# A change to a kernel

A Trainium2 kernel in Tile for eight cores. Each change is traced through the code before it is run; then its result is given, and at the end why.

## The inputs

From the reference program:

~~~python
D_MODEL = 1024
BATCH = 1
SEQ = 256
DEPTH = 2
GRID_W = 64
CTX_LEN = 256
HEAD_DIM = 64
AXIS_DIM = HEAD_DIM // 2
ROPE_THETA = 10000.0
A_HEADS = 6
A_KV = 2
A_GROUP = A_HEADS // A_KV
C_HEADS = 6
C_KV = 2
C_GROUP = C_HEADS // C_KV
POOL_GROUPS = 4
POOL_CH = 64
POOL_WIDTH = POOL_GROUPS * POOL_CH
POOL_WINDOWS = (2, 4, 8, 16)
WINDOW = 128
Q_BLOCK = 128
BAND = Q_BLOCK + 2 * WINDOW
D_FF = 4 * D_MODEL
N_BRANCH = 3
A_QW = A_HEADS * HEAD_DIM
A_KVW = A_KV * HEAD_DIM
C_QW = C_HEADS * HEAD_DIM
C_KVW = C_KV * HEAD_DIM
IN_SPLITS = (A_QW, A_KVW, A_KVW, C_QW, C_KVW, C_KVW, POOL_WIDTH, D_MODEL, D_MODEL, D_MODEL)
IN_WIDTH = A_QW + 2 * A_KVW + C_QW + 2 * C_KVW + POOL_WIDTH + N_BRANCH * D_MODEL
EPS = 1e-6
NEG = -1e30
kernel_name = "hybrid_prefix_gqa_pool_window_block"
_drawn_inputs = setup_float32
def setup_float32(seed: int = 0) -> dict:
    key = jax.random.key(0)
    ks = jax.random.split(key, 24)
    f32 = jnp.float32
    nrm = lambda k, shp, s: jax.random.normal(k, shp, f32) * s
    return {
        "x": nrm(ks[0], (BATCH, SEQ, D_MODEL), 1.0),
        "c": nrm(ks[1], (BATCH, D_MODEL), 1.0),
        "ctx": nrm(ks[2], (BATCH, CTX_LEN, D_MODEL), 1.0),
        "c_ctx": nrm(ks[3], (D_MODEL,), 1.0),
        "w_ada": nrm(ks[4], (DEPTH, D_MODEL, 6 * D_MODEL), 0.5 * D_MODEL ** -0.5),
        "b_ada": nrm(ks[5], (DEPTH, 6 * D_MODEL), 0.02),
        "norm1": 1.0 + nrm(ks[6], (DEPTH, D_MODEL), 0.1),
        "norm2": 1.0 + nrm(ks[7], (DEPTH, D_MODEL), 0.1),
        "w_in": nrm(ks[8], (DEPTH, D_MODEL, IN_WIDTH), D_MODEL ** -0.5),
        "q_norm_a": 1.0 + nrm(ks[9], (DEPTH, HEAD_DIM), 0.1),
        "k_norm_a": 1.0 + nrm(ks[10], (DEPTH, HEAD_DIM), 0.1),
        "q_norm_c": 1.0 + nrm(ks[11], (DEPTH, HEAD_DIM), 0.1),
        "k_norm_c": 1.0 + nrm(ks[12], (DEPTH, HEAD_DIM), 0.1),
        "sink_c": nrm(ks[13], (DEPTH, C_HEADS), 0.5),
        "w_pool": nrm(ks[14], (DEPTH, POOL_GROUPS, POOL_CH, POOL_CH), POOL_CH ** -0.5),
        "pool_scale": 1.0 + nrm(ks[15], (DEPTH, POOL_WIDTH), 0.1),
        "w_br_a": nrm(ks[16], (DEPTH, A_QW, D_MODEL), A_QW ** -0.5),
        "w_br_b": nrm(ks[17], (DEPTH, POOL_WIDTH, D_MODEL), POOL_WIDTH ** -0.5),
        "w_br_c": nrm(ks[18], (DEPTH, C_QW, D_MODEL), C_QW ** -0.5),
        "w_out": nrm(ks[19], (DEPTH, D_MODEL, D_MODEL), D_MODEL ** -0.5),
        "w_mlp1": nrm(ks[20], (DEPTH, D_MODEL, D_FF), D_MODEL ** -0.5),
        "w_mlp2": nrm(ks[21], (DEPTH, D_FF, D_MODEL), D_FF ** -0.5),
    }
def setup_float32(seed=0):
    import zlib
    import numpy as np
    out = dict(_drawn_inputs(seed))
    spreads = {}
    factors = {'ctx': 3.212,
     'q_norm_a': 8.0,
     'k_norm_a': 8.0,
     'q_norm_c': 8.0,
     'k_norm_c': 8.0,
     'sink_c': 8.0,
     'pool_scale': 2.729}
    for name, (base, spread) in spreads.items():
        noise = np.random.default_rng([zlib.crc32(name.encode()), seed]).standard_normal(out[name].shape)
        drawn = base * np.exp(spread * noise) if base else spread * noise
        out[name] = __import__('jax').numpy.asarray(drawn.astype(out[name].dtype))
    for name, factor in factors.items():
        out[name] = (out[name] * factor).astype(out[name].dtype)
    return out
def setup_inputs():
    return {k: jnp.asarray(v).astype(jnp.bfloat16) for k, v in setup_float32(0).items()}
~~~

## The kernel

This version passes the check below. Parts that the changes do not touch are left out, as marked.

~~~python
import numpy as np
import ml_dtypes
import concourse.bass as bass
from concourse import mybir
A = mybir.ActivationFunctionType
O = mybir.AluOpType
BF = mybir.dt.bfloat16
F32 = mybir.dt.float32
I32 = mybir.dt.int32
AX = mybir.AxisListType.X
ALL = ("core_a", "core_b", "hbm")
EPS = 1e-6
GROUPS = [list(range(8))]
_END = object()
# ... lines 15 to 29 left out
NB = 128 + 256
def _tables():
    tf = np.zeros((8, 128, NF), np.float32)
    tb = np.zeros((8, 128, NB), np.float32)
# ... lines 34 to 39 left out
    for pid in range(8):
# ... lines 41 to 62 left out
        for j, b in enumerate((half, 1 - half)):
            tb[pid, :, 128 + j * 128:256 + j * 128] = Pm[b * BLK:(b + 1) * BLK]
    return tf, tb.astype(ml_dtypes.bfloat16)
def kernel(tc, ins, outs):
    with tc.sbuf_pool(name="sb", bufs=1) as sb, tc.sbuf_pool(name="wk", bufs=2) as wk, \
            tc.psum_pool(name="ps", bufs=7) as ps:
        _Kernel(tc, ins, outs, sb, wk, ps).run()
class _Kernel:
    def __init__(self, tc, ins, outs, sb, wk, ps):
        self.tc, self.nc, self.ins, self.outs = tc, tc.nc, ins, outs
        self.sb, self.wk, self.ps = sb, wk, ps
        self.n = 0
        self.loads = []
    def t(self, shape, dt, name):
        self.n += 1
        return self.sb.tile(shape, dt, name=f"{name}_{self.n}", tag=f"{name}_{self.n}")
    def w(self, shape, dt, tag):
        self.n += 1
        if tag in SINGLE or tag[:-1] in SINGLE:
            return self.sb.tile(shape, dt, name=f"{tag}_{self.n}", tag=tag)
        return self.wk.tile(shape, dt, name=f"{tag}_{self.n}", tag=tag)
    def p(self, cols=512, dt=F32):
        self.n += 1
        return self.ps.tile([128, cols], dt, name=f"ps_{self.n}", tag="b")
    def load(self, out, in_, window=2):
        i = self.nc.sync.dma_start(out=out, in_=in_)
        if len(self.loads) >= window:
            self.tc.add_manual_dep(
                i.ins, self.loads[-window].ins.name,
                mybir.DependencyInfo(mybir.DependencyClass.Sync, mybir.DependencyReason.DATA),
# ... lines 93 to 118 stand in the diff
        tfd, tbd = nc.inline_tensor(tf, name="tabf"), nc.inline_tensor(tb, name="tabb")
        idd = nc.inline_tensor(np.eye(128).astype(ml_dtypes.bfloat16), name="ident")
        self.xin = []
        for s in range(2):
            self.xin.append(self.sb.tile([128, 2, 1024], BF, name="xin%d" % s, tag="xh%d" % s))
# ... lines 124 to 129 left out
        self.idb = self.id[:]
        z = self.t([128, 1], F32, "actw")
        nc.scalar.activation(z[:], self.ones32[:, 0:1], A.Tanh)
        xv = ins["x"][0].rearrange("(b p) f -> p b f", p=128)
        for b in range(2):
            self.load(self.xin[0][:, b], xv[:, b], 8)
        pid = nc.sync.partition_id()
        self.pid = pid
        self.wadaA = self.t([128, 8, 256], BF, "wadaA")
        wa = ins["w_ada"][:, :, :].rearrange("l (k p) n -> l p k n", p=128)
        self.load(self.wadaA[:], wa[0][:, :, bass.ds(pid * 256, 256)], 8)
# ... lines 141 to 146 left out
        self.load(self.tf[:], tfd[bass.ds(pid, 1)].rearrange("o p n -> p (o n)"), 8)
        self.W = [dict(), dict()]
        self.gn = self.t([128, 4, 2, 64], BF, "gn")
        for j, nm in enumerate(("q_norm_a", "q_norm_c", "k_norm_a", "k_norm_c")):
            q.dma_start(out=self.gn[:, j], in_=ins[nm][:, :].unsqueeze(0).to_broadcast([128, 2, 64]))
        self.load_wq(0, 8)
        self.load(self.xin[1][:], ins["ctx"][0].rearrange("(b p) f -> p b f", p=128), 8)
        self.tb = self.t([128, NB], BF, "tb")
# ... lines 155 to 157 left out
    def load_wq(self, l, window=1):
        ins, pid, W = self.ins, self.pid, self.W[l]
# ... lines 160 to 167 left out
        self.load(wq[:, :, 320:384], wi[:, :, bass.ds(grp * 64 + 1280, 64)], window)
    def load_wg(self, l, window=1):
        ins, pid, W = self.ins, self.pid, self.W[l]
        wi = ins["w_in"][l].rearrange("(k p) n -> p k n", p=128)
        wg = W["g"] = self.t([128, 3, 8, 128], BF, "wg")
        for j, b in enumerate((0, 2, 1)):
            self.load(wg[:, j], wi[:, :, bass.ds(pid * 128 + 1536 + 1024 * b, 128)], window)
    def load_small(self):
        nc, ins = self.nc, self.ins
        pid = self.pid
        kv, grp = (pid // 2) % 2, pid // 2
# ... lines 179 to 181 left out
        with nc.allow_non_contiguous_dma("small"):
            self.load(self.sink[:], ins["sink_c"][:, bass.ds(kv * 3, 3)].unsqueeze(0).to_broadcast([128, 2, 3]), 8)
            for l in range(2):
                self.load(self.wpool[:, l, :], ins["w_pool"][l, bass.ds(grp, 1)].rearrange("o c d -> (o c) d"), 8)
                self.load(self.psc[64:128, l:l + 1], ins["pool_scale"][l, bass.ds(grp * 64, 64)].unsqueeze(1), 8)
        self.xown = []
        for nm in ("x", "ctx"):
            xo = self.t([128, 2, 128], BF, "xo")
            self.load(xo[:], ins[nm][0].rearrange("(b p) f -> p b f", p=128)[:, :, bass.ds(pid * 128, 128)], 8)
            self.xown.append(xo)
    def load_br(self, l, window=1):
        ins, W = self.ins, self.W[l]
        w01 = W["b01"] = self.t([128, 2, 2, 128], BF, "wb01")
        w2 = W["b2"] = self.t([128, 4, 128], BF, "wb2")
        for br, nm in enumerate(("w_br_a", "w_br_c")):
            v = ins[nm][l].rearrange("(kv r) n -> r kv n", r=192)
            self.load(w01[:, br], v[0:128], window)
            self.load(w2[0:64, br * 2:br * 2 + 2], v[128:192], window)
        wb = W["bb"] = self.t([128, 4, 128], BF, "wbb")
# ... lines 201 to 215 stand in the diff
            w1 = self.t([128, 8, 512], BF, "w1")
            w2 = self.t([128, 4, 1024], BF, "w2")
        else:
            big = self.sb.tile([128, 8192], BF, name="wmlp1", tag="big")
            w1 = big[:, 0:4096].rearrange("p (k n) -> p k n", k=8)
            w2 = big[:, 4096:8192].rearrange("p (k n) -> p k n", k=4)
        W["1"], W["2"] = w1, w2
        v = ins["w_mlp1"][l].rearrange("(k p) n -> p k n", p=128)
        for h in range(2):
            self.load(w1[:, h * 4:h * 4 + 4], v[:, h * 4:h * 4 + 4], window)
        v = ins["w_mlp2"][l].rearrange("(k p) n -> p k n", p=128)
        for h in range(2):
            self.load(w2[:, h * 2:h * 2 + 2], v[:, h * 2:h * 2 + 2], window)
    def gather(self, dst, src, pat="R p f -> S p R f", rearrange=None):
        cc = self.cc
        sem = cc.sems[self.sem_i]
        self.sem_i += 1
        if rearrange:
            inc = cc.remote_dma_broadcast_einops(dst, src, remote_sem=sem, rearrange=rearrange)
        else:
            inc = cc.remote_dma_broadcast_einops(dst, src, remote_sem=sem, repeat=pat)
        cc.wait_inc(sem, inc, acquire=[dst])
    def ada_cond(self):
        nc = self.nc
        V, S, T = nc.vector, nc.scalar, nc.tensor
        pt = self.p(1024, BF)
        T.transpose(pt[:, 0:16], self.crow[:], self.idb[0:16, 0:16])
        th = self.t([128, 16], F32, "th")
        S.activation(th[:], pt[:, 0:16], A.Tanh, scale=0.5)
        cs = self.t([128, 16], F32, "cs")
        V.scalar_tensor_tensor(cs[:], th[:], 1.0, pt[:, 0:16], O.add, O.mult)
        self.cT = self.t([128, 16], BF, "cT")
        V.tensor_scalar(self.cT[:], cs[:], 0.5, None, O.mult)
    def ada_setup(self):
        V, T = self.nc.vector, self.nc.tensor
# ... lines 251 to 256 left out
        ma = self.nc.scalar.activation(mA[:], pa[:, 0:4], A.Copy)
# ... lines 258 to 260 left out
        self.gather(self.eA[:], mA[:])
    def ada_vec(self):
        V, T = self.nc.vector, self.nc.tensor
        pr = self.p(1024, BF)
# ... lines 265 to 280 stand in the diff
        V.tensor_tensor(tmp[:], self.vec[:, 96:128].rearrange("p (i r) -> p i r", r=8),
                        self.tf[:, 264:272].unsqueeze(1).to_broadcast([128, 4, 8]), O.mult)
        V.reduce_sum(self.nw[:], tmp[:], axis=AX)
# ... lines 284 to 291 stand in the diff
        o = self.t([128, 12], F32, "own")
        tmp = self.t([128, 12, 8], F32, "owntmp")
        i0 = k0 // 8
        src = self.ada[l][:].rearrange("p (i r v) -> p i v r", i=6, r=8)
        oh = self.tf[:, 264:272].unsqueeze(1).unsqueeze(1).to_broadcast([128, 6 - i0, 2, 8])
        tv = tmp[:].rearrange("p (i v) r -> p i v r", i=6)[:, i0:]
        V.tensor_tensor(tv, src[:, i0:], oh, O.mult)
        V.reduce_sum(o[:, 2 * i0:12], tmp[:, 2 * i0:12, :], axis=AX)
        nw = self.nw
        g1h = self.g1h[l] = self.t([128, 2], F32, "g1h")
        V.tensor_scalar(g1h[:], o[:, 4:6], 0.5, None, O.mult)
        gs = self.gsc2[l] = self.t([128, 2], F32, "gs2")
        V.tensor_scalar(gs[:], o[:, 8:10], 1.0, nw[:, 2 + l:3 + l], O.add, O.mult)
        self.g2[l] = o[:, 10:12]
        keys = [("sh2_%d" % l, 3)]
        if l == 1:
            gs = self.gsc1[1] = self.t([128, 2], F32, "gs1")
            V.tensor_scalar(gs[:], o[:, 2:4], 1.0, nw[:, 1:2], O.add, O.mult)
            keys.append(("sh1_1", 0))
        for key, i in keys:
            sb = self.shb[key] = self.t([128, 16], BF, "shb")
            V.tensor_copy(sb[:], self.ada[l][:, i * 16:(i + 1) * 16])
    def head_tables(self, l):
        V = self.nc.gpsimd
        if l == 0:
            self.g5, self.ts, self.tx, self.nsk, self.snk = [], [], [], [], []
        g = self.t([128, 2, 64], F32, "g5")
# ... lines 319 to 322 left out
        ts = self.t([128, 5, 64], F32, "ts")
        tx = self.t([128, 5, 64], F32, "tx")
        cos = self.tf[:, 0:128].rearrange("p (b d) -> p b d", b=2)
        sin = self.tf[:, 128:256].rearrange("p (b d) -> p b d", b=2)
        for a, n, i, b in ((0, 3, 0, 0), (3, 2, 1, 2)):
            c = cos[:, 0:1].to_broadcast([128, 3, 64]) if b == 0 else cos
            w = g[:, i:i + 1].to_broadcast([128, n, 64])
            V.tensor_tensor(ts[:, a:a + n], w, c, O.mult)
            for e in range(2):
                sn = sin[:, 0:1, e::2].to_broadcast([128, 3, 32]) if b == 0 else sin[:, :, e::2]
                V.tensor_tensor(tx[:, a:a + n, e::2], w[:, :, 1 - e::2], sn, O.mult)
        self.g5.append(g)
        self.ts.append(ts)
        self.tx.append(tx)
    def head_tables2(self):
        V = self.nc.vector
        self.nsk, self.snk = [], []
        for l in range(2):
# ... lines 341 to 344 left out
            self.snk.append(sk)
            self.nsk.append(nk)
        self.pscf = self.t([128, 2], F32, "pscf")
        V.tensor_copy(self.pscf[64:128, :], self.psc[64:128, :])
    def h0_norm(self, s):
        V, S, T = self.nc.vector, self.nc.scalar, self.nc.tensor
        xt = self.xin[s]
        ss = self.t([128, 2], F32, "ss0")
        V.scalar_tensor_tensor(self.junk2[:], xt[:, 0], 1.0, xt[:, 0], O.mult, O.mult, accum_out=ss[:, 0:1])
        S.activation(self.junk[:], xt[:, 1], A.Square, accum_out=ss[:, 1:2])
        yield
        v = self.t([128, 2], F32, "v0")
        V.tensor_scalar(v[:], ss[:], KAPPA / 1024, KAPPA * EPS, O.mult, O.add)
        rs = self.rsqrt(v[:], [128, 2], "r0")
        for h in range(2):
            a = slice(h * 512, h * 512 + 512)
# ... lines 361 to 375 stand in the diff
        po = self.p(1024, BF)
        for b in range(2):
            T.transpose(po[:, b * 128:(b + 1) * 128], self.xown[s][:, b], self.idb)
        xo = self.t([128, 256], F32, "res")
        S.activation(xo[:], po[:, 0:256], A.Copy)
        self.res[s] = xo
    def ada0(self):
        V = self.nc.vector
        a = self.t([128, 16, 2], F32, "ada0")
        V.tensor_tensor(a[:].rearrange("p (r j) v -> p r j v", r=8),
                        self.eA[:].rearrange("p r (j v) -> p r j v", v=2),
                        self.vec[:, 0:16].rearrange("p (r j) -> p r j", r=8).unsqueeze(3).to_broadcast([128, 8, 2, 2]),
                        O.add)
        g = self.t([128, 8, 2], F32, "gsc0")
# ... lines 390 to 405 stand in the diff
        pb = self.p()
        for k in range(8):
            col = s * 1 + 2 * k
            T.matmul(pb[:, 0:c1 - c0], lhsT=sh[:, col:col + 1].to_broadcast([128, 128]),
                     rhs=self.W[l]["q"][:, k, c0:c1], start=(k == 0), stop=(k == 7))
        b = self.t([128, c1 - c0], F32, "brow")
        S.activation(b[:], pb[:, 0:c1 - c0], A.Copy)
        return b
    def proj(self, l, h, kv_only=False):
        T = self.nc.tensor
        W = self.W[l]["q"]
        za, zb = self.p(), self.p()
        if kv_only:
            for b, z in ((0, za), (1, zb)):
# ... lines 420 to 422 left out
        else:
            for k in range(8):
                T.matmul(za[:, 0:384], lhsT=h[:, k, bass.ds(self.off_m, 128)], rhs=W[:, k, :],
                         start=(k == 0), stop=(k == 7))
            for k in range(8):
                T.matmul(zb[:, 0:192], lhsT=h[:, k, bass.ds(self.off_o, 128)], rhs=W[:, k, 192:384],
                         start=(k == 0), stop=(k == 7))
        return za, zb
    def heads(self, l, s, za, zb, out, rs=None, brow=None, kv_only=False):
        nc = self.nc
        V, S, T = nc.vector, nc.scalar, nc.tensor
        c = "xc"[s]
        n0 = 3 if kv_only else 0
        nu = 64 if kv_only else 128
        vu = self.t([128, 2, 128], BF, "vu")
        out["vu"] = vu
# ... lines 439 to 445 stand in the diff
            r0 = 0 if kv_only else 2
            b0 = 0 if kv_only else 192
            w = 64 if kv_only else 256
            V.scalar_tensor_tensor(z5[:, n0:4].rearrange("p h d -> p (h d)"), za[:, 0:w], rs[:, r0:r0 + 1],
                                   brow[:, 0:w] if not kv_only else brow[:, 0:64], O.mult, O.add)
            V.scalar_tensor_tensor(z5[:, 4], zb[:, 0:64], rs[:, r0 + 1:r0 + 2], brow[:, b0:b0 + 64], O.mult, O.add)
            zm, zk1 = z5[:, 0:4].rearrange("p h d -> p (h d)"), z5[:, 4]
        if kv_only and rs is not None:
            zm = z5[:, 0:4].rearrange("p h d -> p (h d)")
# ... lines 455 to 526 stand in the diff
            V.tensor_scalar(sc[:, 1], rq[:, 0:3], -0.125, None, O.mult)
            out["sc"] = sc
        for b, z in ((0, za), (1, zb)):
            o0 = (256 if b == 0 else 64) if not kv_only else 64
            if rs is None:
                S.activation(vu[:, b, 0:nu], z[:, o0:o0 + nu], A.Copy)
            else:
                r0 = 0 if kv_only else 2
# ... lines 535 to 540 stand in the diff
        pg = [self.p(), self.p()]
        dst = [pg[0][:, 0:256], pg[0][:, 256:512], pg[1][:, 0:256]]
        for j in range(3):
            for k in range(8):
                T.matmul(dst[j], lhsT=W[:, j, k, :], rhs=h[:, k, 0:256], start=(k == 0), stop=(k == 7))
        return pg
    def gate_act(self, pg, g):
        S = self.nc.scalar
        S.activation(g[:, 0:2], pg[0][:].rearrange("p (j t) -> p j t", j=2), A.Tanh, scale=0.5)
        S.activation(g[:, 2], pg[1][:, 0:256], A.Tanh, scale=0.5)
    def gate_bias(self, l, s):
        T, V = self.nc.tensor, self.nc.vector
        W = self.W[l]["g"]
        sh = self.shb["sh1_%d" % l]
        pb = self.p()
        for j in range(3):
            for k in range(8):
                T.matmul(pb[:, j:j + 1], lhsT=W[:, j, k, :], rhs=sh[:, 2 * k + s:2 * k + s + 1],
                         start=(k == 0), stop=(k == 7))
        bb = self.t([128, 3], F32, "gbias")
        V.tensor_scalar(bb[:], pb[:, 0:3], 0.5, None, O.mult)
        return bb
    def gate_act1(self, pg, g, rsb, bb):
        V, S = self.nc.vector, self.nc.scalar
        dst = [pg[0][:, 0:256], pg[0][:, 256:512], pg[1][:, 0:256]]
        for j in range(3):
            tmp = self.w([128, 256], F32, "gtmp")
            V.tensor_tensor(tmp[:], dst[j], rsb[:], O.mult)
            S.activation(g[:, j], tmp[:], A.Tanh, scale=0.5, bias=bb[:, j:j + 1])
    def attention(self, l, s, q, kvs, use_mask, ot):
        nc = self.nc
        V, S, T = nc.vector, nc.scalar, nc.tensor
        c = "xc"[s]
        nk = 2 * len(kvs)
        qT, qsc = q["qT"], q["sc"]
        sc = []
        pS = None
        for h in range(3):
            if nk == 4 or h % 2 == 0:
                pS = self.p()
                base = 0
            else:
                base = 256
            for i, kv in enumerate(kvs):
                kT, klT = kv["kT"], kv["klT"]
                if use_mask and i == 0:
# ... lines 587 to 601 stand in the diff
        ex = self.w([128, 3], F32, "ex" + c)
        P = self.w([128, 3, nk * 128], BF, "P" + c)
        lsum = self.w([128, 3], F32, "lsum" + c)
        for h in range(3):
            V.reduce_max(rm[:, h:h + 1], sc[h], axis=AX)
            V.scalar_tensor_tensor(nm[:, h:h + 1], rm[:, h:h + 1], qsc[:, 1, h:h + 1], self.nsk[l][:, h:h + 1],
                                   O.mult, O.min)
            S.activation(P[:, h], sc[h], A.Exp, scale=qsc[:, 0, h:h + 1], bias=nm[:, h:h + 1],
                         accum_out=lsum[:, h:h + 1])
# ... lines 611 to 617 stand in the diff
        V.reciprocal(r[:], lt[:])
# ... lines 619 to 625 stand in the diff
            for h in range(3):
                T.matmul(pp[:, h * 128:(h + 1) * 128], lhsT=P[:, h, kb * 128:(kb + 1) * 128], rhs=dg[:, h],
                         start=True, stop=True)
            if kb % 2:
                S.activation(PT[:, kb], pp[:, 0:384], A.Copy)
# ... lines 631 to 634 left out
        for h in range(3):
            for kb in range(nk):
                T.matmul(dst[h], lhsT=kvs[kb // 2]["vu"][:, kb % 2, 0:64], rhs=PT[:, kb, h * 128:(h + 1) * 128],
                         start=(kb == 0), stop=(kb == nk - 1))
# ... lines 639 to 644 stand in the diff
            T.matmul(pp[0:64, 0:128], lhsT=vu[:, b, 64:128], rhs=self.tb[:, 128 + b * 128:256 + b * 128],
# ... lines 646 to 654 stand in the diff
        ys = []
        for br in range(2):
# ... lines 657 to 663 left out
            ys.append(y)
        pb = self.p()
        for gi in range(4):
            T.matmul(pb[:, 0:256], lhsT=W["bb"][64:128, gi], rhs=eo[64:128, 2 * gi:2 * gi + 2, 128:256],
# ... lines 668 to 671 left out
        V.scalar_tensor_tensor(yb[:], g[:, 2], 1.0, pb[:, 0:256], O.add, O.mult)
# ... lines 673 to 675 left out
    def send_h(self, x, gsc):
        nc = self.nc
        V, S, T = nc.vector, nc.scalar, nc.tensor
        pay = self.t([128, 260], BF, "pay")
        sq = self.w([128, 256], BF, "sqx")
        S.activation(sq[:], x, A.Square)
        V.tensor_scalar(pay[:, 0:256], x, gsc, None, O.mult)
        pq = self.p()
        for b in range(2):
            T.matmul(pq[:, b:b + 1], lhsT=sq[:, b * 128:(b + 1) * 128], rhs=self.ones[:, 0:1], start=True, stop=True)
        V.tensor_copy(pay[:, 256:260].bitcast(F32), pq[:, 0:2])
        return pay
    def recv_h(self, eh, need_mo):
        V = self.nc.vector
# ... lines 690 to 700 left out
    def bcast_rs(self, rs):
        V, S, T = self.nc.vector, self.nc.scalar, self.nc.tensor
        dg = self.w([128, 2, 128], F32, "dgr")
        for b in range(2):
            V.tensor_scalar(dg[:, b], self.idb, rs[:, b:b + 1], None, O.mult)
        pr = self.p()
        T.matmul(pr[:, 0:256], lhsT=self.ones32[:], rhs=dg[:], start=True, stop=True)
        rsb = self.w([128, 256], F32, "rsb")
        S.activation(rsb[:], pr[:, 0:256], A.Copy)
        return rsb
    def w_out(self, l, s, ey):
        V, T = self.nc.vector, self.nc.tensor
# ... lines 713 to 718 left out
    def mlp_bias(self, l):
        V, T = self.nc.vector, self.nc.tensor
        W1 = self.W[l]["1"]
        sh = self.shb["sh2_%d" % l]
        pb = self.p()
# ... lines 724 to 730 left out
    def mlp1(self, l, s, eh, bb):
        V, S, T = self.nc.vector, self.nc.scalar, self.nc.tensor
        W1 = self.W[l]["1"]
        rs = self.recv_h(eh, False)
        h1 = self.w([128, 4, 256], BF, "h1")
        rsb = None
        for mm in range(2):
# ... lines 738 to 743 left out
            if rsb is None:
                rsb = self.bcast_rs(rs)
# ... lines 746 to 753 left out
    def mlp2(self, l, h1):
        V, S, T = self.nc.vector, self.nc.scalar, self.nc.tensor
# ... lines 756 to 766 left out
    def reduce(self, l, s, ep):
        V, T = self.nc.vector, self.nc.tensor
        pr = self.p()
        for k in range(8):
            T.matmul(pr[:, 0:256], lhsT=self.idb, rhs=ep[:, k], start=(k == 0), stop=(k == 7))
# ... lines 772 to 774 left out
    def merge_send(self, l, s, E, g):
        y = self.merge(l, s, E["o", l, s], g)
        self.gather(E["y", l, s], y[:])
    def out_send(self, l, s, E):
        self.w_out(l, s, E["y", l, s])
        pay = self.send_h(self.res[s][:], self.gsc2[l][:, s:s + 1])
        self.gather(E["h", l, s][:].bitcast(I32), pay[:].bitcast(I32))
    def reduce_send(self, s, E):
        self.reduce(0, s, E["p", 0, s])
        pay = self.send_h(self.res[s][:], self.gsc1[1][:, s:s + 1])
        self.gather(E["n", 0, s][:].bitcast(I32), pay[:].bitcast(I32))
    def warm(self, n):
        for _ in range(n):
            self.nc.tensor.matmul(self.wup[:], lhsT=self.wu[:, 0:128], rhs=self.wu[:], start=True, stop=True)
    @staticmethod
    def weave(*gens):
        gens = [iter(g) for g in gens]
        while gens:
            gens = [g for g in gens if next(g, _END) is not _END]
    def run(self):
        nc, tc = self.nc, self.tc
        V, S, T = nc.vector, nc.scalar, nc.tensor
        pt = nc.tensor.partition_id()
        self.off_m = nc.tensor.snap((pt % 2) * 128)
        self.off_o = nc.tensor.snap(128 - (pt % 2) * 128)
        pv = nc.vector.partition_id()
        self.half = nc.vector.snap(pv % 2)
# ... lines 802 to 809 stand in the diff
            return b
        sl = [[eb(260) for _ in range(3)] for _ in range(2)]
        E = {}
        for s in range(2):
            a, b, c = sl[s]
            E["o", 0, s] = E["p", 0, s] = a[:, :, 0:256]
            E["y", 0, s], E["n", 0, s] = b[:, :, 0:256], b
            E["h", 0, s] = c
        a, b, c = sl[0]
        E["o", 1, 0] = E["p", 1, 0] = a[:, :, 0:256]
        E["y", 1, 0], E["h", 1, 0] = c[:, :, 0:256], b
# ... lines 821 to 826 left out
        nc.gpsimd.memset(self.wu[:], 1.0)
        V.memset(self.ones32[:], 1.0)
# ... lines 829 to 844 stand in the diff
        out = self.outs[0]
        nc.sync.dma_start(out=out[0].rearrange("(b p) f -> p b f", p=128),
                          in_=eF.rearrange("p b r f -> p b (r f)"))
    @staticmethod
# ... lines 849 to 857 stand in the diff
        self.warm(6)
        step(nx, 2)
        self.ada_setup()
# ... lines 861 to 918 stand in the diff
        self.out_send(0, 1, E)
        self.ada_vectors(1)
        self.warm(6)
        h1x = self.mlp1(0, 0, E["h", 0, 0], bb)
        h1c = self.mlp1(0, 1, E["h", 0, 1], bb)
        part = self.mlp2(0, h1x)
        self.gather(E["p", 0, 0], part[:], rearrange="R p S f -> S p R f")
        part = self.mlp2(0, h1c)
        self.gather(E["p", 0, 1], part[:], rearrange="R p S f -> S p R f")
# ... lines 928 to 933 stand in the diff
        mb = self.mlp_bias(1)
        rs = self.recv_h(eh, True)
# ... lines 936 to 963 stand in the diff
        self.warm(12)
        self.merge_send(1, 0, E, g)
        self.warm(14)
        self.out_send(1, 0, E)
        self.warm(14)
        h1x = self.mlp1(1, 0, E["h", 1, 0], mb)
        part = self.mlp2(1, h1x)
        self.gather(E["p", 1, 0], part[:], rearrange="R p S f -> S p R f")
        self.warm(12)
        self.reduce(1, 0, E["p", 1, 0])
# ... lines 974 to 976 left out
        for b in range(2):
            T.transpose(pf[:, b * 128:(b + 1) * 128], xb[:, b * 128:(b + 1) * 128], self.idb)
        fo = self.t([128, 2, 128], BF, "fo")
        V.tensor_copy(fo[:], pf[:, 0:256].rearrange("p (b f) -> p b f", b=2))
        self.gather(eF, fo[:], pat="R p b f -> S p b R f")
~~~

## The check

Each version is built for the chip and then run in the instruction-level simulator with its race detector on. The run must end, and the outputs must be finite and agree with the reference within bounds. A version can fail by a data race, a semaphore race, a deadlock, NaN or inf, wrong values, a read of memory that it has not written, or a refusal by the build. The simulator fills memory that was never written with NaN and refuses most reads of bytes that still belong to an earlier tile. Tile gives a tile its slot at its first write; tiles of one tag take their slots in the order in which the code first writes them, while other ready work may be reordered; a deadlock over slots is found when the kernel is built.

## Change 1, to the kernel above

~~~diff
--- before.py
+++ after.py
@@ -93,26 +93,30 @@
                 reason="bounded load queue")
         self.loads.append(i)
         return i
-    def rsqrt(self, V, shape, tag, fill=None):
+    def rsqrt_steps(self, V, shape, tag):
         v = self.nc.vector
         y0 = self.w(shape, F32, tag + "y")
         a = self.w(shape, F32, tag + "a")
         w = self.w(shape, F32, tag + "w")
         q = self.w(shape, F32, tag + "q")
         y = self.w(shape, F32, tag + "r")
-        fill = iter(fill or ())
         v.tensor_scalar(y0[:].bitcast(I32), V.bitcast(I32), -0.5, float(0x5F300000), O.mult, O.add)
-        next(fill, None)
+        yield
         v.tensor_tensor(a[:], y0[:], y0[:], O.mult)
-        next(fill, None)
+        yield
         v.tensor_tensor(w[:], a[:], V, O.mult)
-        next(fill, None)
+        yield
         v.scalar_tensor_tensor(q[:], w[:], K1, w[:], O.add, O.mult)
-        next(fill, None)
+        yield
         v.scalar_tensor_tensor(y[:], q[:], K0, y0[:], O.add, O.mult)
-        for _ in fill:
-            pass
         return y
+    def rsqrt(self, V, shape, tag):
+        g = self.rsqrt_steps(V, shape, tag)
+        while True:
+            try:
+                next(g)
+            except StopIteration as e:
+                return e.value
     def load_first(self):
         nc, ins = self.nc, self.ins
         tf, tb = _tables()
@@ -201,15 +205,14 @@
         self.load(wb[64:128], ins["w_br_b"][l].rearrange("(g r) n -> r g n", r=64), window)
         wo = W["o"] = self.t([128, 8, 128], BF, "wo")
         self.load(wo[:], ins["w_out"][l].rearrange("(k p) n -> p k n", p=128), window)
-    def load_ada(self):
+    def load_ada(self, l, window):
         wa = self.ins["w_ada"][:, :, :].rearrange("l (k p) n -> l p k n", p=128)
-        self.wadaB = self.sb.tile([128, 8, 1280], BF, name="wadaB", tag="big")
+        if l == 0:
+            self.wadaB = self.sb.tile([128, 8, 1280], BF, name="wadaB", tag="big")
+        c0, c1, base, n = ((0, 512, 2048, 512), (512, 1280, 0, 768))[l]
         for h in range(2):
-            self.load(self.wadaB[:, h * 4:h * 4 + 4, 0:512],
-                      wa[0][:, h * 4:h * 4 + 4, bass.ds(self.pid * 512 + 2048, 512)], 4)
-        for h in range(2):
-            self.load(self.wadaB[:, h * 4:h * 4 + 4, 512:1280],
-                      wa[1][:, h * 4:h * 4 + 4, bass.ds(self.pid * 768, 768)], 4)
+            self.load(self.wadaB[:, h * 4:h * 4 + 4, c0:c1],
+                      wa[l][:, h * 4:h * 4 + 4, bass.ds(self.pid * n + base, n)], window)
     def load_mlp(self, l, window=1):
         ins, W = self.ins, self.W[l]
         if l == 0:
@@ -265,16 +268,19 @@
         T.transpose(pr[:, 0:128], self.rows[:], self.idb)
         self.vec = self.t([128, 128], F32, "vec")
         V.tensor_copy(self.vec[:], pr[:, 0:128])
-    def ada_rest(self):
-        V, T = self.nc.vector, self.nc.tensor
+    def ada_rest(self, l):
+        S, T = self.nc.scalar, self.nc.tensor
+        j0, j1 = ((0, 4), (4, 10))[l]
         pb = self.p()
-        for j in range(10):
+        for j in range(j0, j1):
             for k in range(8):
                 T.matmul(pb[:, 2 * j:2 * j + 2], lhsT=self.wadaB[:, k, j * 128:(j + 1) * 128],
                          rhs=self.cT[:, k::8], start=(k == 0), stop=(k == 7))
-        mB = self.t([128, 20], F32, "mB")
-        V.tensor_copy(mB[:], pb[:, 0:20])
-        self.gather(self.eB[:], mB[:])
+        mB = self.t([128, 2 * (j1 - j0)], F32, "mB")
+        S.activation(mB[:], pb[:, 2 * j0:2 * j1], A.Copy)
+        self.gather(self.eB[l][:], mB[:])
+    def ada_own(self):
+        V = self.nc.vector
         self.ada = [self.t([128, 96], F32, "ada") for _ in range(2)]
         tmp = self.t([128, 4, 8], F32, "nwtmp")
         self.nw = self.t([128, 4], F32, "nw")
@@ -284,8 +290,8 @@
         self.g1h, self.gsc2, self.g2, self.gsc1, self.shb = {}, {}, {}, {}, {}
     def ada_vectors(self, l):
         V = self.nc.vector
-        c0, n, k0 = ((0, 4, 16), (8, 6, 0))[l]
-        e = self.eB[:, :, c0:c0 + 2 * n].rearrange("p r (j v) -> p r j v", v=2)
+        n, k0 = ((4, 16), (6, 0))[l]
+        e = self.eB[l][:].rearrange("p r (j v) -> p r j v", v=2)
         b = self.vec[:, l * 48 + k0:l * 48 + 48].rearrange("p (r j) -> p r j", r=8).unsqueeze(3)
         V.tensor_tensor(self.ada[l][:, 2 * k0:96].rearrange("p (r j v) -> p r j v", r=8, v=2), e,
                         b.to_broadcast([128, 8, n, 2]), O.add)
@@ -361,15 +367,14 @@
             V.tensor_scalar(xt[:, 0, a], xt[:, 0, a], rs[:, 0:1], None, O.mult)
             V.tensor_scalar(xt[:, 1, a], xt[:, 1, a], rs[:, 1:2], None, O.mult)
         yield
-        pts = []
-        for q in range(2):
+        pts = {}
+        for ks in ((0, 1, 2), (3, 4, 5, 6), (7,)):
             pt = self.p(1024, BF)
             v4 = pt[:].rearrange("p (k t) -> p k t", k=4)
-            for k in range(4):
+            for i, k in enumerate(ks):
                 for b in range(2):
-                    kk = q * 4 + k
-                    T.transpose(v4[:, k, b * 128:(b + 1) * 128], xt[:, b, kk * 128:(kk + 1) * 128], self.idb)
-            pts.append(v4)
+                    T.transpose(v4[:, i, b * 128:(b + 1) * 128], xt[:, b, k * 128:(k + 1) * 128], self.idb)
+                pts[k] = v4[:, i]
         self.xnT[s] = pts
     def own_res(self, s):
         T, S = self.nc.tensor, self.nc.scalar
@@ -390,16 +395,15 @@
         V.scalar_tensor_tensor(g[:], a[:, 8:16], 1.0, self.vec[:, 96:104].unsqueeze(2).to_broadcast([128, 8, 2]),
                                O.add, O.mult)
         self.a0, self.g0 = a, g
-    def h0_mod(self, s):
+    def h0_mod(self, s, h):
         V, S = self.nc.vector, self.nc.scalar
-        h = self.sb.tile([128, 8, 256], BF, name="h0_%d" % s, tag="xh%d" % s)
-        for k in (0, 4, 1, 5, 2, 6, 7, 3):
-            src = self.xnT[s][k // 4][:, k % 4]
+        for k in (0, 3, 1, 4, 2, 5, 6, 7):
+            src = self.xnT[s][k]
             if k > 2:
                 V.tensor_scalar(h[:, k], src, self.g0[:, k, s:s + 1], self.a0[:, k, s:s + 1], O.mult, O.add)
+                yield
             else:
                 S.activation(h[:, k], src, A.Identity, scale=self.g0[:, k, s:s + 1], bias=self.a0[:, k, s:s + 1])
-        return h
     def bias_rows(self, l, s, c0, c1):
         S, T = self.nc.scalar, self.nc.tensor
         sh = self.shb["sh1_%d" % l]
@@ -439,7 +443,7 @@
         z5 = self.w([128, 5, 64], F32, "z5" + c)
         if rs is None:
             S.activation(z5[:, 0:4].rearrange("p h d -> p (h d)"), za[:, 0:256], A.Copy)
-            V.tensor_copy(z5[:, 4], zb[:, 0:64])
+            S.activation(z5[:, 4], zb[:, 0:64], A.Copy)
             zm, zk1 = z5[:, 0:4].rearrange("p h d -> p (h d)"), z5[:, 4]
         else:
             a = 192 if kv_only else 256
@@ -455,72 +459,70 @@
         slots = [zm[:, j * 64:(j + 1) * 64] for j in range(4)] + [zk1]
         ss = self.w([128, 5], F32, "ssq" + c)
         jk = self.w([128, 5, 64], BF, "sqj" + c)
-        yield
         for j in range(n0, 5):
             if rs is not None and j in (1, 4):
                 V.scalar_tensor_tensor(jk[:, j], slots[j], 1.0, slots[j], O.mult, O.mult, accum_out=ss[:, j:j + 1])
             else:
                 S.activation(jk[:, j], slots[j], A.Square, accum_out=ss[:, j:j + 1])
         f = self.w([128, 5, 64], F32, "f" + c)
-        def rotate():
-            z4 = zm.rearrange("p (h d) -> p h d", d=64)
-            z1 = zk1.unsqueeze(1)
-            if s == 1:
-                if n0 == 0:
-                    V.tensor_tensor(f[:, 0:3], z4[:, 0:3], self.g5[l][:, 0:1].to_broadcast([128, 3, 64]), O.mult)
-                    yield
-                V.tensor_tensor(f[:, 3], z4[:, 3], self.g5[l][:, 1], O.mult)
+        yield "z"
+        if s == 1:
+            z4 = z5[:]
+            if n0 == 0:
+                V.tensor_tensor(f[:, 0:3], z5[:, 0:3], self.g5[l][:, 0:1].to_broadcast([128, 3, 64]), O.mult)
                 yield
-                V.tensor_tensor(f[:, 4], zk1, self.g5[l][:, 1], O.mult)
+            V.tensor_tensor(f[:, 3:5], z5[:, 3:5], self.g5[l][:, 1:2].to_broadcast([128, 2, 64]), O.mult)
+            yield
+        else:
+            tb = self.w([128, 5, 64], F32, "ropeb")
+            V.tensor_tensor(f[:], z5[:], self.ts[l][:], O.mult)
+            yield
+            for e in range(2):
+                V.tensor_tensor(tb[:, :, e::2], z5[:, :, 1 - e::2], self.tx[l][:, :, e::2], O.mult)
                 yield
-                return
-            tb = self.w([128, 5, 64], F32, "ropeb")
-            for a, n, z in ((0, 4, z4), (4, 1, z1)):
-                V.tensor_tensor(f[:, a:a + n], z, self.ts[l][:, a:a + n], O.mult)
-                yield
-                for e in range(2):
-                    V.tensor_tensor(tb[:, a:a + n, e::2], z[:, :, 1 - e::2], self.tx[l][:, a:a + n, e::2], O.mult)
-                    yield
             V.tensor_tensor(f[:], f[:], tb[:], O.add)
-        fill = rotate()
-        if s == 0:
-            next(fill)
-            next(fill)
-        yield
+        yield "f"
         v = self.w([128, 5], F32, "vq" + c)
         V.tensor_scalar(v[:, n0:5], ss[:, n0:5], KAPPA / 64, KAPPA * EPS, O.mult, O.add)
-        next(fill, None)
-        rq = self.rsqrt(v[:, n0:5], [128, 5 - n0], "rq%d%s" % (n0, c), fill)
+        yield
+        if not kv_only:
+            qs = self.w([128, 3, 2, 64], BF, "qs" + c)
+            V.tensor_copy(qs[:, :, 0], f[:, 0:3])
+            yield
+        rq = yield from self.rsqrt_steps(v[:, n0:5], [128, 5 - n0], "rq%d%s" % (n0, c))
+        if not kv_only:
+            V.tensor_tensor(qs[:, :, 1], f[:, 0:3], qs[:, :, 0], O.subtract)
         yield
         ks = self.w([128, 2, 2, 64], BF, "ks" + c)
-        kl = self.w([128, 2, 64], BF, "kl" + c)
+        kl = self.w([128, 2, 2, 64], BF, "kl" + c)
         k0 = 3 - n0
         for b in range(2):
             S.activation(ks[:, b], f[:, 3 + b:4 + b].to_broadcast([128, 2, 64]), A.Copy, scale=rq[:, k0 + b:k0 + b + 1])
-        if not kv_only:
-            qs = self.w([128, 3, 2, 64], BF, "qs" + c)
-            V.tensor_copy(qs[:, :, 0], f[:, 0:3])
-            V.tensor_tensor(qs[:, :, 1], f[:, 0:3], qs[:, :, 0], O.subtract)
+            yield
         for b in range(2):
-            V.scalar_tensor_tensor(kl[:, b], f[:, 3 + b], rq[:, k0 + b:k0 + b + 1], ks[:, b, 0], O.mult, O.subtract)
-        yield
+            V.scalar_tensor_tensor(kl[:, b], f[:, 3 + b:4 + b].to_broadcast([128, 2, 64]), rq[:, k0 + b:k0 + b + 1],
+                                   ks[:, b], O.mult, O.subtract)
+            yield
+        yield "s"
         pt = self.p(1024, BF)
         kT = self.t([128, 2, 128], BF, "kT")
-        klT = self.t([64, 2, 128], BF, "klT")
+        klT = self.t([128, 2, 128], BF, "klT")
+        for b in range(2):
+            T.transpose(pt[:, 384 + b * 128:512 + b * 128], ks[:, b].rearrange("p a d -> p (a d)"), self.idb)
         if not kv_only:
+            pq = self.p(1024, BF)
             qT = self.t([128, 3, 128], BF, "qT")
             for h in range(3):
-                T.transpose(pt[:, h * 128:(h + 1) * 128], qs[:, h].rearrange("p a d -> p (a d)"), self.idb)
-            S.activation(qT[:].rearrange("p h t -> p (h t)"), pt[:, 0:384], A.Copy)
+                T.transpose(pq[:, h * 128:(h + 1) * 128], qs[:, h].rearrange("p a d -> p (a d)"), self.idb)
             out["qT"] = qT
         for b in range(2):
-            T.transpose(pt[:, 384 + b * 128:512 + b * 128], ks[:, b].rearrange("p a d -> p (a d)"), self.idb)
+            T.transpose(pt[:, 640 + b * 128:768 + b * 128], kl[:, b].rearrange("p a d -> p (a d)"), self.idb)
+        if not kv_only:
+            S.activation(qT[:].rearrange("p h t -> p (h t)"), pq[:, 0:384], A.Copy)
         V.tensor_copy(kT[:].rearrange("p h t -> p (h t)"), pt[:, 384:640])
-        for b in range(2):
-            T.transpose(pt[0:64, 640 + b * 128:768 + b * 128], kl[:, b], self.idb)
-        S.activation(klT[:].rearrange("p h t -> p (h t)"), pt[0:64, 640:896], A.Copy)
+        V.tensor_copy(klT[:].rearrange("p h t -> p (h t)"), pt[:, 640:896])
         out["kT"], out["klT"] = kT, klT
-        yield
+        yield "T"
         if not kv_only:
             sc = self.w([128, 2, 3], F32, "qsc" + c)
             V.tensor_scalar(sc[:, 0], rq[:, 0:3], 0.125, None, O.mult)
@@ -535,6 +537,7 @@
                 bo = 64 if kv_only else 256
                 V.scalar_tensor_tensor(vu[:, b, 0:nu], z[:, o0:o0 + nu], rs[:, r0 + b:r0 + b + 1],
                                        brow[:, bo:bo + nu], O.mult, O.add)
+        yield "v"
     def gate_mm(self, l, h):
         T = self.nc.tensor
         W = self.W[l]["g"]
@@ -587,15 +590,15 @@
                     for b in range(2):
                         d = pS[:, b * 128:(b + 1) * 128]
                         T.matmul(d, lhsT=qT[:, h], rhs=kT[:, b], start=True, stop=False)
-                        T.matmul(d, lhsT=qT[0:64, h], rhs=klT[:, b], start=False, stop=(b == 0))
+                        T.matmul(d, lhsT=qT[:, h], rhs=klT[:, b], start=False, stop=(b == 0))
                         if b:
                             T.matmul(d, lhsT=self.idb, rhs=self.tb[:, 0:128], start=False, stop=True)
                 else:
                     d = pS[:, base + i * 256:base + (i + 1) * 256]
                     T.matmul(d, lhsT=qT[:, h], rhs=kT[:], start=True, stop=False)
-                    T.matmul(d, lhsT=qT[0:64, h], rhs=klT[:], start=False, stop=True)
+                    T.matmul(d, lhsT=qT[:, h], rhs=klT[:], start=False, stop=True)
             sc.append(pS[:, base:base + nk * 128])
-        yield
+        yield "S"
         rm = self.w([128, 3], F32, "rm" + c)
         nm = self.w([128, 3], F32, "nm" + c)
         es = self.w([128, 3], F32, "es" + c)
@@ -611,7 +614,7 @@
             yield
         V.tensor_tensor(es[:], self.snk[l][:], nm[:], O.add)
         S.activation(ex[:], es[:], A.Exp)
-        yield
+        yield "E"
         lt = self.w([128, 3], F32, "lt" + c)
         V.tensor_tensor(lt[:], lsum[:], ex[:], O.add)
         r = self.w([128, 3], F32, "rl" + c)
@@ -619,7 +622,7 @@
         dg = self.w([128, 3, 128], BF, "dg" + c)
         for h in range(3):
             V.tensor_scalar(dg[:, h], self.idb, r[:, h:h + 1], None, O.mult)
-        yield
+        yield "D"
         PT = self.w([128, 4, 384], BF, "PT")
         for kb in range(nk):
             pp = self.p()
@@ -639,6 +642,9 @@
         V.tensor_copy(ot[:, 0:128], po[:, 0:128])
         S.activation(ot[0:64, 128:256], po[0:64, 128:256], A.Copy)
     def pool_branch(self, l, vu, ot):
+        g = self.pool_steps(l, vu, ot)
+        self.step(g, 9)
+    def pool_steps(self, l, vu, ot):
         V, S, T = self.nc.vector, self.nc.scalar, self.nc.tensor
         pp = self.p()
         for b in range(2):
@@ -646,9 +652,11 @@
                      start=(b == 0), stop=(b == 1))
         pd = self.w([64, 128], BF, "pooled")
         V.tensor_copy(pd[:], pp[0:64, 0:128])
+        yield
         pm = self.p()
         T.matmul(pm[64:128, 0:128], lhsT=self.wpool[:, l], rhs=pd[:], start=True, stop=True)
         V.tensor_scalar(ot[64:128, 128:256], pm[64:128, 0:128], self.pscf[64:128, l:l + 1], None, O.mult)
+        yield
     def merge(self, l, s, eo, g):
         V, T = self.nc.vector, self.nc.tensor
         W = self.W[l]
@@ -802,8 +810,8 @@
         self.other = nc.vector.snap(1 - pv % 2)
         self.res, self.xnT = {}, {}
         self.eA = self.t([128, 8, 4], F32, "eA")
-        self.eB = self.t([128, 8, 20], F32, "eB")
-        bufs = [self.eA[:], self.eB[:]]
+        self.eB = [self.t([128, 8, 8], F32, "eB"), self.t([128, 8, 12], F32, "eC")]
+        bufs = [self.eA[:], self.eB[0][:], self.eB[1][:]]
         def eb(cols):
             b = self.t([128, 8, cols], BF, "ex")
             bufs.append(b[:])
@@ -829,16 +837,17 @@
         V.memset(self.ones[:], 1.0)
         self.wup = self.ps.tile([128, 512], F32, name="wup", tag="wup", bufs=1)
         self.load_first()
+        self.load_ada(0, 8)
         self.load_br(0, 8)
-        self.load_ada()
-        self.load_mlp(0, 2)
+        self.load_mlp(0, 4)
+        self.load_ada(1, 1)
         self.load_wq(1)
         self.load_wg(1)
         self.load_br(1)
         self.load_mlp(1)
         self.sem_i = 0
         eng = mybir.EngineType
-        with tc.collective(replica_groups=GROUPS, shared_outs=bufs, sems=17) as cc, \
+        with tc.collective(replica_groups=GROUPS, shared_outs=bufs, sems=18) as cc, \
                 tc.manual_schedule(engines={eng.PE, eng.DVE, eng.Activation}):
             self.cc = cc
             self.body(E, eF)
@@ -849,9 +858,16 @@
     def step(g, n=1):
         for _ in range(n):
             next(g, None)
+    @staticmethod
+    def until(label, *gens):
+        while True:
+            for i, g in enumerate(gens):
+                r = next(g, _END)
+                if i == 0 and (r is _END or r == label):
+                    return
     def body(self, E, eF):
         V, S, T = self.nc.vector, self.nc.scalar, self.nc.tensor
-        step = self.step
+        step, until = self.step, self.until
         self.warm(7)
         nx, ncx = self.h0_norm(0), self.h0_norm(1)
         self.ada_cond()
@@ -861,58 +877,71 @@
         self.warm(5)
         step(nx)
         self.ada_vec()
-        self.warm(5)
+        self.warm(7)
         self.head_tables(0)
         self.ada0()
-        h = [self.h0_mod(0), None]
+        h = [self.sb.tile([128, 8, 256], BF, name="h0_%d" % s, tag="xh%d" % s) for s in range(2)]
+        step(self.h0_mod(0, h[0]), 9)
         step(ncx)
         zx = self.proj(0, h[0])
-        self.warm(3)
+        self.warm(4)
         step(ncx)
         step(ncx)
-        self.warm(4)
+        self.warm(6)
         qx, qc = {}, {}
         hx = self.heads(0, 0, *zx, qx)
-        step(hx, 2)
-        h[1] = self.h0_mod(1)
+        until("z", hx)
+        until("f", hx)
+        mc = self.h0_mod(1, h[1])
+        until(None, mc)
+        until("s", hx, mc)
+        step(mc, 9)
         zc = self.proj(0, h[1])
+        until("T", hx)
         pgx = self.gate_mm(0, h[0])
-        step(hx, 2)
         hc = self.heads(0, 1, *zc, qc)
-        step(hc, 2)
-        step(hx)
-        step(hc)
-        step(hx, 2)
-        step(hc)
+        until("z", hc)
+        until("v", hx)
+        until("s", hc)
         self.head_tables2()
         self.head_tables(1)
-        pgc = self.gate_mm(0, h[1])
-        step(hc, 9)
         gs = [self.t([128, 3, 256], BF, "gate") for _ in range(2)]
         ox, oc = self.t([128, 256], BF, "ot"), self.t([128, 256], BF, "ot")
+        px, pc = self.pool_steps(0, qx["vu"], ox), self.pool_steps(0, qc["vu"], oc)
+        step(px)
+        self.warm(6)
+        until("T", hc)
+        until("v", hc)
+        step(px)
+        self.warm(3)
         ax, ac = self.attention(0, 0, qx, [qx, qc], True, ox), self.attention(0, 1, qc, [qc], False, oc)
-        step(ax)
+        until("S", ax)
+        until("S", ac)
+        pgc = self.gate_mm(0, h[1])
+        self.ada_rest(0)
+        step(pc)
+        self.warm(2)
+        until("E", ax)
+        until("D", ax)
+        step(pc)
         self.gate_act(pgx, gs[0])
-        step(ac)
-        self.gate_act(pgc, gs[1])
-        self.warm(4)
-        step(ax, 4)
-        self.pool_branch(0, qx["vu"], ox)
-        self.warm(4)
-        self.pool_branch(0, qc["vu"], oc)
         self.warm(3)
-        step(ac, 3)
+        until("E", ac)
         step(ax, 9)
         self.gather(E["o", 0, 0], ox[:])
+        until("D", ac)
         step(ac, 9)
         self.gather(E["o", 0, 1], oc[:])
+        self.gate_act(pgc, gs[1])
         self.own_res(0)
         self.own_res(1)
-        self.ada_rest()
+        self.ada_own()
+        self.ada_vectors(0)
         self.warm(4)
         self.merge_send(0, 0, E, gs[0])
+        self.warm(2)
         self.merge_send(0, 1, E, gs[1])
-        self.ada_vectors(0)
+        self.ada_rest(1)
         self.warm(4)
         self.out_send(0, 0, E)
         bb = self.mlp_bias(0)
@@ -928,6 +957,7 @@
         self.reduce_send(0, E)
         brow = self.bias_rows(1, 0, 0, 384)
         browc = self.bias_rows(1, 1, 192, 320)
+        self.warm(4)
         self.reduce_send(1, E)
         eh, ehc = E["n", 0, 0], E["n", 0, 1]
         gb = self.gate_bias(1, 0)
@@ -936,28 +966,26 @@
         zx = self.proj(1, eh)
         qx, qc = {}, {}
         hx = self.heads(1, 0, *zx, qx, rs=rs, brow=brow)
-        step(hx, 3)
+        until("s", hx)
         pg = self.gate_mm(1, eh)
         rsc = self.recv_h(ehc, False)
-        step(hx)
+        until("T", hx)
         zc = self.proj(1, ehc, kv_only=True)
         hc = self.heads(1, 1, *zc, qc, rs=rsc, brow=browc, kv_only=True)
-        step(hc, 2)
-        self.warm(4)
-        step(hx, 9)
-        step(hc)
-        self.warm(6)
-        step(hc)
-        step(hc, 9)
+        until("z", hc)
+        until("v", hx)
+        until("s", hc)
+        rsb = self.bcast_rs(rs)
+        self.warm(10)
+        until("T", hc)
+        until("v", hc)
         ot = self.t([128, 256], BF, "ot")
         g = self.t([128, 3, 256], BF, "gate")
         ax = self.attention(1, 0, qx, [qx, qc], True, ot)
-        step(ax)
-        rsb = self.bcast_rs(rs)
-        self.warm(4)
+        until("S", ax)
         self.pool_branch(1, qx["vu"], ot)
-        step(ax, 4)
-        self.warm(8)
+        until("D", ax)
+        self.warm(16)
         step(ax, 9)
         self.gather(E["o", 1, 0], ot[:])
         self.gate_act1(pg, g, rsb, gb)
~~~

### Trace

**Step 1. Hunks in order.**
- `rsqrt` becomes a generator `rsqrt_steps` plus a driver; same five DVE operations and tags.
- `load_ada(l, window)` splits the `wadaB` load (tag "big") into columns 0:512 and 512:1280.
- `ada_rest(l)` splits the matmuls into j 0..3 and 4..9, evacuates on ACT instead of DVE, and gathers into `eB[l]`; `ada_own` holds the remainder.
- `ada_vectors` reads `eB[l]` whole.
- `h0_norm` uses three PSUM tiles for the transposes instead of two.
- `h0_mod` becomes a generator writing a given `h`.
- `heads` gets labels, `kl` and `klT` double in width, a new PSUM tile `pq` holds q, and `z5[:, 4]` is copied by ACT.
- `attention` contracts the `klT` product over 128 rows and gets labels.
- `pool_steps` splits the pool branch.
- `eB` becomes two buffers, `sems=18`.
- `until` is added and `body` is reordered: `gate_mm(0, h[1])` and `ada_rest(0)` move behind both score stages.

**Step 2. rsqrt.** `yield from self.rsqrt_steps(...)` hands back `y` through `return y`; the driver returns `e.value`. The `fill` callers are gone, since `heads` was the one that passed it. Values are unchanged.

**Step 3. Ada split.** Do columns and sizes agree? For l=0, `c0, c1` = 0, 512, and j 0..3 reads 0:512, giving 8 PSUM columns into a tile of 2·(4−0)=8; `eB[0]` is [128,8,8]. For l=1, j 4..9 reads 512:1280 and columns 8:20 are copied, 12 wide; `eC` is [128,8,12]. `ada_vectors` uses n=4 and n=6 with v=2, so 8 and 12. The base for l=0 is 2048 with stride 512, as in the removed lines. There is one more gather, and `sems` rises from 17 to 18. `self.ada` and `self.nw` come from `ada_own()`, called before `ada_vectors(0)`. Names and bytes match.

**Step 4. h0 path.** `pts` maps 0–2, 3–6 and 7 to three tiles; `v4` holds four entries of 256 bf16, so four keys at most fit, and ks has at most four. `h0_mod` covers all eight k; five of them yield, so `step(..., 9)` finishes it. `until(None, mc)` returns at the first bare yield, with k=0 and k=3 issued. The tile `h[1]` with tag "xh1" is created before `ncx` ends, but takes its slot at its first write, inside `mc`, after the third `step(ncx)` emitted the transposes that read `xin[1]`. No use of the old tile is traced after that write.

**Step 5. klT over 128 rows.** Does the extra half add garbage? `kl` is [128,2,2,64], both copies written by the broadcast `scalar_tensor_tensor`. The transposed 128 rows hold kl twice. `qT` holds the high half and the low half of q, so the new product is (hi+lo)·kl, a finer sum than hi·kl. All 128 rows of `klT` are written by `V.tensor_copy(klT..., pt[:, 640:896])`. Columns 384..896 fit in 1024 bf16. In `heads`, `f[:, 3:5]` is written for s=1 with `kv_only`, and `qs` is guarded by `not kv_only`. Values hold.

**Step 6. PSUM slots up to the scores.** The pool has `bufs=7` for tag "b", and `wup` has the eighth bank. Live tiles by hand:
- `proj` x: 2. The third `step(ncx)` adds 3, giving 5.
- `until("s", hx, mc)` emits the last readers of those 3. `proj` c adds 2: at most 7 while they drain, then 4.
- `until("T", hx)` adds `pt` and `pq`: 6, both evacuated inside, back to 4.
- `pgx = self.gate_mm(0, h[0])` adds 2: 6.
- `until("v", hx)` emits the last reads of `zx`: 4.
- `step(px)`: `pp` is taken and read by `pd`. `until("T", hc)` peaks at 6, `until("v", hc)` frees `zc`: 2 left, both of `pgx`.
- The second `step(px)` takes and frees `pm`.

**Step 7. The scores and pgc.** How many slots are held when `pgc` starts? `ax` has `kvs=[qx, qc]`, so nk=4 and `if nk == 4 or h % 2 == 0` allocates at h=0, 1, 2: 3 tiles. `ac` has nk=2 and allocates at h=0 and h=2: 2 tiles. Neither generator reads its scores before `yield "S"`. Live: 2 (`pgx`) + 3 + 2 = 7, which is every slot. Then `pgc = self.gate_mm(0, h[1])` first-writes an eighth tile, and a ninth.

Which release can come? `pgx` is read only by `self.gate_act(pgx, gs[0])`, after `until("D", ax)`. The `ax` tiles are read by `V.reduce_max(rm[:, h:h + 1], sc[h], axis=AX)` and by the Exp, in `until("E", ax)`. The `ac` tiles are read in `until("E", ac)`, later still.

**Step 8. Can those readers run while PE waits?** They sit on DVE and ACT, so a full pool alone would not be a cycle. What stands ahead of them on those engines decides. The region runs under `tc.manual_schedule(engines={eng.PE, eng.DVE, eng.Activation})`, taken here as written order on those three.
- ACT: `ada_rest(0)` is called between `pgc` and `until("E", ax)`. Its `S.activation(mB[:], pb[:, 2 * j0:2 * j1], A.Copy)` precedes the Exp on ACT. It needs the `pb` matmuls, which follow the `pgc` matmuls on PE, and `pb` itself is a tenth tile of the tag.
- DVE: `step(pc)` puts `V.tensor_copy(pd[:], pp[0:64, 0:128])` ahead of the first `reduce_max`. It needs the `pp` matmul, again behind `pgc` on PE.

So PE waits for a slot; every slot needs an ACT or DVE reader; ACT waits on `pb` and DVE on `pp`, both behind PE's wait. The Trainium skill states that ScalarE and VectorE queues are strict FIFO and that MATMULs start in program order, so nothing slips past once so issued. The cycle closes at the first `pgc` matmul, for both engines independently.

The old order bears out the count: `pgx` 2 + `pgc` 2 + `ax` 3 = 7, then `gate_act(pgx, ...)` stood before `step(ac)`'s two tiles.

**Step 9. Could the scheduler rescue it?** Tiles of one tag are first written in code order, so `pb` and `pp` cannot take slots ahead of `pgc`. Only moving the Exp and reduce ahead of `mB` and `pd` would help, which the manual order on ACT and DVE excludes.

**Step 10. Layer 1.** `pg` 2 + three score tiles = 5, and the pool branch uses one tile at a time up to 7, each read at once. `rsb` comes before the scores. No overflow there.

**Step 11. Weighing.** Arithmetic, shapes, gathers and operands hold. The slot cycle at `pgc` is certain under written order and is met when the build places tiles, before any simulation. The forecast is a deadlock found at build; the remaining doubt is how strictly `manual_schedule` keeps the order.

Verdict before the run: it deadlocks (chance of passing: 7 in 100).

### Result

The version deadlocked.

~~~text
concourse.bass_interp.DeadlockException: Deadlock detected!
Tile ps_144_655 (needed by I-657, InstMatmult from kernel.py::548) is waiting for a slot of tag 'b' of pool 'ps' (bufs=7); all of that tag's slots are held by ps_100_493, ps_101_494, ps_139_623, ps_140_631, ps_141_639, ps_142_647, ps_143_652.
Tile wmlp1_215 (needed by I-216, InstDMACopy from kernel.py::88) is waiting for a slot of tag 'big' of pool 'sb' (bufs=1); all of that tag's slots are held by wadaB_175.
If the tiles on a line above must be live at the same time, raise bufs= for their tag or give some of them another tag.
Core 0, ins I-217, InstDMACopy from kernel.py::88 deadlocked waiting for instruction I-216, InstDMACopy from kernel.py::88 to complete in instruction I-217
Core 0, ins I-218, InstDMACopy from kernel.py::88 deadlocked waiting for instruction I-217, InstDMACopy from kernel.py::88 to complete in instruction I-218
Core 0, ins I-658, InstMatmult from kernel.py::548 deadlocked waiting for instruction I-657, InstMatmult from kernel.py::548 to start in instruction I-658
Core 0, ins I-659, InstMatmult from kernel.py::548 deadlocked waiting for instruction I-658, InstMatmult from kernel.py::548 to start in instruction I-659
Core 0, ins I-664, InstMatmult from kernel.py::548 deadlocked waiting for instruction I-663, InstMatmult from kernels/tile_ow
~~~

## Trying a fix

Steps 7 and 8 found it: ps_144 is the first `pgc` tile; ps_100 and ps_101 are `pgx`, ps_139 to ps_143 the five score tiles. `wmlp1` waits only on `wadaB`'s later readers. Score readers must precede `mB` and `pd` on ACT and DVE. The last message line is cut.

~~~diff
--- before.py
+++ after.py
@@ -918,9 +918,9 @@
         until("S", ax)
         until("S", ac)
+        until("E", ax)
         pgc = self.gate_mm(0, h[1])
         self.ada_rest(0)
         step(pc)
         self.warm(2)
-        until("E", ax)
         until("D", ax)
         step(pc)
~~~

The `ax` maxima and exponentials take no PSUM tile and now precede `mB` and `pd`, so seven held slots fall to four. `pgc` makes six; `pb`, `pp` and `pm` each make seven and are read at once. `gate_act(pgx, gs[0])` then frees two. The PE order stays. `wadaB` is freed by `ada_rest(1)`. The left-out lines of attention and merge, and any race the deadlock hid, remain the risk. Chance of passing: 85 in 100.

The patched version passed the check.

The pass confirms that putting the `ax` maxima and exponentials ahead of `mB` and `pd` opens the cycle, with the loads untouched; the patched version was not run on a chip. The patch cures the fault for the check. It gives up having the `mB` copy, its gather and the `pd` copy ahead of that stage. The cause's "must precede" is too strong: `gate_act` of `pgx` and of `pgc`, both ahead of `mB`, would also do (not run).

## Why change 1 failed

The deciding rule is in the code and the message: tag "b" has `bufs=7`, and a slot returns only after its tile's last reader; with all of the tag's slots held, at least one of those readers must not stand behind work that needs the waiting write. Before the change, `gate_act(pgx, gs[0])` stood ahead of `step(ac)`, `ada_rest` behind both attentions, and the pool branches behind the exponentials of `ax`; that order kept the tag within its slots.

On a chip. The build stops while the instructions are being ordered, so no program exists and nothing reaches a chip.

The trace in hindsight. The forecast was right, by the right cause: step 7's count and step 8's two blocked engines are what the message and the patched version bear out.

Step 9 is false: "Only moving the Exp and reduce ahead of `mB` and `pd` would help". `gate_act(pgx)` and a `gate_act` of `pgc`, both ahead of `mB`, would together also open the cycle, freeing two slots each (not run).

Step 10's "up to 7" is false: 5 plus one pool tile is 6.

Step 8 took the written order on ACT and DVE as given; the printed message shows it only for PE, and the deadlock agrees. Step 1 misdescribes one move: `gate_mm(0, h[1])` went from before the scores to behind them, but `ada_rest` already stood behind both attentions and was moved earlier, ahead of the Exp. It also says that `klT` doubles in width: `klT` goes from 64 to 128 partitions at the same width, and only `kl` doubles in width. The trace missed the wait of `wmlp1` for the slot of `wadaB`, which needed no repair of its own. It named no second fault, and the run showed none.

To carry over. When reordering moves the first write or the last reader of a tag's tiles under a manual schedule, or puts other work ahead of that reader, recount the tag's live tiles at each new first write, then check on every engine whether the freeing reader stands behind work that itself needs that write.
